# A change to a kernel

A Trainium2 kernel in Tile. Each change is traced through the code before it is run; then its result is given, and at the end why.

## The inputs

From the reference program:

~~~python
D_MODEL = 1024
BATCH = 1
SEQ = 256
DEPTH = 1
CHUNK = 64
Q_BLOCK = 128
FOX_HEAD_DIM = 128
N_FOX_HEADS = D_MODEL // FOX_HEAD_DIM
FOX_WIDTH = N_FOX_HEADS * FOX_HEAD_DIM
SGU_GROUP_DIM = 128
N_SGU_GROUPS = D_MODEL // SGU_GROUP_DIM
SGU_WIDTH = N_SGU_GROUPS * SGU_GROUP_DIM
SGU_LEN = 128
D_FF = 4 * D_MODEL
RMS_EPS = 1e-6
LN_EPS = 1e-5
COL_Q = 0
COL_K = COL_Q + FOX_WIDTH
COL_V = COL_K + FOX_WIDTH
COL_F = COL_V + FOX_WIDTH
COL_U = COL_F + N_FOX_HEADS
COL_SV = COL_U + SGU_WIDTH
COL_GA = COL_SV + SGU_WIDTH
COL_GB = COL_GA + D_MODEL
IN_WIDTH = COL_GB + D_MODEL
kernel_name = "fox_gmlp_gated_macaron_block"
_drawn_inputs = setup_inputs
def setup_inputs(seed: int = 0) -> dict:
    key = jax.random.key(seed)
    ks = jax.random.split(key, 24)
    L, D, F = DEPTH, D_MODEL, D_FF
    nrm = lambda k, shape, fan_in: jax.random.normal(k, shape, jnp.float32) * (fan_in ** -0.5)
    gain = lambda k, shape: 1.0 + 0.05 * jax.random.normal(k, shape, jnp.float32)
    return {
        "x": jax.random.normal(ks[0], (BATCH, SEQ, D), jnp.float32),
        "ffn1_pre_g": gain(ks[1], (L, D)),
        "ffn1_w_gate": nrm(ks[2], (L, D, F), D),
        "ffn1_w_up": nrm(ks[3], (L, D, F), D),
        "ffn1_w_down": nrm(ks[4], (L, F, D), F),
        "ffn1_post_g": gain(ks[5], (L, D)),
        "mix_pre_g": gain(ks[6], (L, D)),
        "w_in": nrm(ks[7], (L, D, IN_WIDTH), D),
        "b_forget": jax.random.uniform(ks[8], (L, N_FOX_HEADS), jnp.float32, 2.0, 6.0),
        "sgu_ln_g": gain(ks[9], (L, SGU_WIDTH)),
        "sgu_ln_b": 0.02 * jax.random.normal(ks[10], (L, SGU_WIDTH), jnp.float32),
        "sgu_w_s": nrm(ks[11], (L, N_SGU_GROUPS, SGU_LEN, SGU_LEN), SGU_LEN),
        "sgu_b_s": 1.0 + 0.02 * jax.random.normal(ks[12], (L, N_SGU_GROUPS, SGU_LEN), jnp.float32),
        "w_out": nrm(ks[13], (L, D, D), D),
        "mix_post_g": gain(ks[14], (L, D)),
        "ffn2_pre_g": gain(ks[15], (L, D)),
        "ffn2_w_gate": nrm(ks[16], (L, D, F), D),
        "ffn2_w_up": nrm(ks[17], (L, D, F), D),
        "ffn2_w_down": nrm(ks[18], (L, F, D), F),
        "ffn2_post_g": gain(ks[19], (L, D)),
    }
def setup_inputs(seed=0):
    import zlib
    import numpy as np
    out = dict(_drawn_inputs(seed))
    spreads = {}
    factors = {'sgu_ln_g': 2.715, 'sgu_ln_b': 6.899, 'sgu_b_s': 5.957, 'ffn2_post_g': 3.609}
    for name, (base, spread) in spreads.items():
        noise = np.random.default_rng([zlib.crc32(name.encode()), seed]).standard_normal(out[name].shape)
        drawn = base * np.exp(spread * noise) if base else spread * noise
        out[name] = __import__('jax').numpy.asarray(drawn.astype(out[name].dtype))
    for name, factor in factors.items():
        out[name] = (out[name] * factor).astype(out[name].dtype)
    return out
~~~

## The kernel

This version passes the check below. Lines that stand in the diff are not repeated here, as marked.

~~~python
from contextlib import ExitStack
import numpy as np
import concourse.bass as bass
import concourse.tile as tile
from concourse import mybir
from concourse._compat import with_exitstack
F32 = mybir.dt.float32
F32R = mybir.dt.float32r
AF = mybir.ActivationFunctionType
ALU = mybir.AluOpType
AX = mybir.AxisListType
PSUM = bass.MemoryType.PSUM
P = 128
D = 1024
T = 256
NT = T // P
FF = 4096
NF = FF // P
KT = D // P
H = 8
HD = 128
# ... lines 22 to 41 stand in the diff
        return psum.tile([P, 512], F32, tag="ps", name=name)
    def mid_tile(shape, name):
        return mid.tile(shape, F32, tag="m", name=name)
    x = const.tile([P, NT, D], F32, name="x")
    for t in range(NT):
        nc.sync.dma_start(out=x[:, t, :], in_=a["x"][t])
    xT = const.tile([P, KT, NT, 2, P], F32R, name="xT")
    ident = const.tile([P, P], F32, name="ident")
    power = const.tile([P, 4], F32, name="power")
    nc.vector.memset(power, -0.5)
    def gain(name, by=D):
        g = gains.tile([P, D], F32, tag="g", name=f"g_{name}")
        for c in range(0, D, by):
            nc.sync.dma_start(out=g[:, c:c + by], in_=a[name][:, c:c + by].broadcast_to([P, by]))
        return g
    def split(hi, lo, src):
        return [nc.scalar.copy(out=hi, in_=src),
                nc.vector.tensor_tensor(out=lo, in0=src, in1=hi.bitcast(F32), op=ALU.subtract)]
    def in_order(instructions):
        last = {}
        for i in instructions:
            if i.ins.engine in last:
                tc.add_manual_dep(i.ins, last[i.ins.engine], mybir.DependencyInfo(
                    mybir.DependencyClass.NoSync, mybir.DependencyReason.DATA), reason="in_order")
            last[i.ins.engine] = i.ins.name
    def load(src, name, parts=1):
        raw = raws.tile([P, 2048], F32, tag="raw", name=f"raw_{name}")
        for c in range(0, 2048, 2048 // parts):
# ... lines 70 to 89 stand in the diff
    def tick():
        now = [e for e in pending if e[0] <= 1]
        pending[:] = [e for e in pending if e[0] > 1]
        for e in pending:
            e[0] -= 1
        for e in now:
            e[1]()
    def square_sum(srcs, name, vector=None):
        ms = small.tile([P, 2], F32, tag="ms", name=f"ms_{name}")
        for c, src in enumerate(srcs):
            if vector is not None and c == 1:
                junk = mid_tile([P, 512], f"junk_{name}{c}")
                vector.append(nc.vector.scalar_tensor_tensor(out=junk, in0=src, scalar=1.0 / D, in1=src, op0=ALU.mult,
                                                             op1=ALU.mult, accum_out=ms[:, c:c + 1]))
                continue
            junk = small.tile([P, 512], mybir.dt.bfloat16, tag="junk", name=f"junk_{name}{c}", bufs=1)
            nc.scalar.activation(out=junk, in_=src, func=AF.Square, scale=1.0 / 32.0, accum_out=ms[:, c:c + 1])
        return ms
    def rstd(ms, name, trace=None):
        r = small.tile([P, 1], F32, tag="r", name=f"r_{name}")
        done = [nc.gpsimd.tensor_scalar(out=r, in0=ms[:, 0:1], scalar1=ms[:, 1:2], scalar2=RMS_EPS, op0=ALU.add,
                                        op1=ALU.add),
                nc.gpsimd.tensor_tensor(out=r, in0=r, in1=power[:, 0:1], op=ALU.pow)]
        if trace is not None:
            trace.extend(done)
        return r
    def halves(v):
        return [v[:, c * 512:(c + 1) * 512] for c in range(2)]
    def to_xT(t, c, src, name):
        ps = bank(f"tp_{name}{t}{c}")
        for i in range(4):
            nc.tensor.transpose(out=ps[:, i * P:(i + 1) * P], in_=src[:, i * P:(i + 1) * P], identity=ident)
        dst = xT[:, c * 4:c * 4 + 4, t]
        return split(dst[:, :, 0, :], dst[:, :, 1, :], ps.rearrange("p (k c) -> p k c", c=P))
    def normed(t, c, r, g, name):
        hn = mid_tile([P, 512], f"hn_{name}{t}{c}")
        return hn, nc.vector.scalar_tensor_tensor(out=hn, in0=halves(x[:, t])[c], scalar=r, in1=g[c], op0=ALU.mult,
                                                  op1=ALU.mult)
    def pre_norm(t, g, name):
        r = rstd(square_sum(halves(x[:, t]), f"{name}{t}"), f"{name}{t}")
        hs = [normed(t, c, r, halves(g), name)[0] for c in range(2)]
        def go():
            for c in range(2):
                to_xT(t, c, hs[c], name)
        return go
    def post_norm(t, ys, g, half, name):
        ms = square_sum(ys, f"{name}{t}")
        ygs = []
        for c in range(2):
            yg = mid_tile([P, 512], f"yg_{name}{t}{c}")
            nc.vector.scalar_tensor_tensor(out=yg, in0=ys[c], scalar=half, in1=halves(g)[c], op0=ALU.mult, op1=ALU.mult)
            ygs.append(yg)
        r = rstd(ms, f"{name}{t}")
        for xc, yg in zip(halves(x[:, t]), ygs):
            nc.vector.scalar_tensor_tensor(out=xc, in0=yg, scalar=r, in1=xc, op0=ALU.mult, op1=ALU.add)
    def wide(ps, lhs):
        top = ps.rearrange("p (t a c) -> p t a c", a=2, c=P)[:, :, 0, :]
        for k in range(KT):
            hi, lo = lhs(k)
            nc.tensor.matmul(ps, lhsT=hi, rhs=xT[:, k], start=k == 0, stop=False, skip_group_check=True)
            nc.tensor.matmul(top, lhsT=lo, rhs=xT[:, k, :, 0, :], start=False, stop=k == KT - 1, skip_group_check=True)
    def wide_sum(ps, name, scale=1.0):
        pv = ps.rearrange("p (t a c) -> p t a c", a=2, c=P)
        n = pv.shape[1]
        low = mid_tile([P, n, P], f"low_{name}")
        nc.scalar.activation(out=low, in_=pv[:, :, 1, :], func=AF.Copy, scale=scale)
        s = mid_tile([P, n, P], f"s_{name}")
        if scale == 1.0:
            nc.vector.tensor_tensor(out=s, in0=pv[:, :, 0, :], in1=low, op=ALU.add)
# ... lines 159 to 290 stand in the diff
        wf = small.tile([P, KT, H], F32, tag="wf", name="wf", bufs=1)
# ... lines 292 to 304 stand in the diff
            nc.vector.tensor_copy(out=idr[:, 1], in_=mask)
            nc.vector.tensor_tensor(out=pick, in0=ident[0:64, 0:H], in1=ident[0:64, 32:32 + H], op=ALU.add)
            nc.vector.tensor_copy(out=cs, in_=zero[0:64].unsqueeze(2).broadcast_to([64, 3, P]))
        later(FORGET, lambda: forget_gates(wfs, bf, zero, cs))
        return cs, idr, pick
    def forget_gates(wfs, bf, zero, cs):
        fps = bank("fps")
        for k in range(KT):
            nc.tensor.matmul(fps, lhsT=wfs[:, k, :], rhs=xT[:, k], start=k == 0, stop=k == KT - 1)
        fv = fps.rearrange("p (t a c) -> p t a c", t=NT, a=2)
        fl = mid_tile([H, NT, P], "fl")
        fa = mid_tile([H, NT, P], "fa")
        nc.scalar.activation(out=fa, in_=fv[0:H, :, 1], func=AF.Identity, bias=bf)
        nc.vector.tensor_tensor(out=fl, in0=fv[0:H, :, 0], in1=fa, op=ALU.add)
        for part in range(2):
            fa = mid_tile([H, NT, P], f"fa{part}")
            nc.scalar.copy(out=fa, in_=fv[32:32 + H, :, part])
            nc.vector.tensor_tensor(out=fl, in0=fl, in1=fa, op=ALU.add)
        fa = mid_tile([H, NT, P], "fabs")
        nc.vector.scalar_tensor_tensor(out=fa, in0=fl, scalar=-1.0, in1=fl, op0=ALU.mult, op1=ALU.max)
        nc.scalar.activation(out=fa, in_=fa, func=AF.Exp, scale=-1.0)
        nc.scalar.activation(out=fa, in_=fa, func=AF.Ln, bias=1.0)
        nc.vector.tensor_scalar(out=fl, in0=fl, scalar1=-1.0, scalar2=0.0, op0=ALU.mult, op1=ALU.max)
        nc.vector.tensor_tensor(out=fl, in0=fl, in1=fa, op=ALU.add)
        cc = mid_tile([H, NT, P], "cc")
        fl, cf = [v.rearrange("p t c -> p (t c)") for v in (fl, cc)]
        nc.vector.tensor_tensor_scan(out=cf, data0=fl, data1=zero[0:H].broadcast_to([H, NT * P]), initial=0.0,
                                     op0=ALU.add, op1=ALU.add)
        nc.scalar.copy(out=cs[0:H, 0:2], in_=cc)
        nc.vector.tensor_tensor(out=cs[32:32 + H, 0:2], in0=cc, in1=cs[0:H, 0:2].bitcast(F32), op=ALU.subtract)
# ... lines 335 to 349 stand in the diff
                tick()
        return oA
    def scores(h, qk, v, oA, cs, idr, pick):
        q, k = qk
        S = bank(f"S{h}")
        sts = [S[:, 0:128], S[:, 128:384]]
        nc.tensor.matmul(S[:, 0:384], lhsT=pick[:, h:h + 1].broadcast_to([64, P]), rhs=cs, start=True, stop=False,
                         skip_group_check=True)
        nc.tensor.matmul(S[:, 0:256], lhsT=idr[:, 0, :], rhs=idr[:, 1:2, :].broadcast_to([P, 2, P]), start=False,
                         stop=False, skip_group_check=True)
        nc.tensor.matmul(sts[0], lhsT=q[:, 0, :], rhs=k[:, 0, :], start=False, stop=True, skip_group_check=True)
        nc.tensor.matmul(S[:, 128:256], lhsT=q[:, 1, :], rhs=k[:, 1, :], start=False, stop=True, skip_group_check=True)
        nc.tensor.matmul(S[:, 256:384], lhsT=q[:, 1, :], rhs=k[:, 0, :], start=False, stop=True, skip_group_check=True)
        nmx = small.tile([P, NT], F32, tag="nmx", name=f"nmx{h}")
        sm = small.tile([P, NT], F32, tag="sm", name=f"sm{h}")
        pr = mid_tile([P, 384], f"p{h}")
        for t in range(NT):
            nc.vector.tensor_reduce(out=nmx[:, t:t + 1], in_=sts[t], axis=AX.X, op=ALU.max, negate=True)
            nc.scalar.activation(out=pr[:, t * P:t * P + (t + 1) * P], in_=sts[t], func=AF.Exp,
                                 bias=nmx[:, t:t + 1], accum_out=sm[:, t:t + 1])
        rs = small.tile([P, NT], F32, tag="rs", name=f"rs{h}")
        nc.vector.reciprocal(out=rs, in_=sm)
        hc = slice(h * P, (h + 1) * P)
        def turn():
            tp = bank(f"pT{h}")
            for j in range(3):
                js = slice(j * P, (j + 1) * P)
                nc.tensor.transpose(out=tp[:, js], in_=pr[:, js], identity=ident)
            pT = mid_tile([P, 3, P], f"pT{h}")
            nc.scalar.copy(out=pT, in_=tp[:, 0:384].rearrange("p (j c) -> p j c", c=P))
            later(1, lambda: values(pT))
        def values(pT):
            O = bank(f"O{h}")
            nc.tensor.matmul(O[:, 0:P], lhsT=pT[:, 0, :], rhs=v[:, 0, hc], start=True, stop=True, skip_group_check=True)
            nc.tensor.matmul(O[:, P:2 * P], lhsT=pT[:, 1, :], rhs=v[:, 1, hc], start=True, stop=False, skip_group_check=True)
            nc.tensor.matmul(O[:, P:2 * P], lhsT=pT[:, 2, :], rhs=v[:, 0, hc], start=False, stop=True, skip_group_check=True)
            for t in range(NT):
                nc.vector.tensor_scalar_mul(oA[:, t, hc], O[:, t * P:(t + 1) * P], rs[:, t:t + 1])
        later(TURN, turn)
    def mixer(turn_in):
        v = big.tile([P, NT, D], F32, tag="b", name="v")
        def v_done(t, c, ps):
# ... lines 392 to 400 stand in the diff
        bs = const.tile([P, H], F32, name="bs")
        nc.sync.dma_start(out=bs, in_=a["b_s"])
        lng, lnb = gain("sgu_ln_g"), gain("sgu_ln_b")
        vn = big.tile([P, NT, D], F32, tag="b", name="vn")
        def sv_done(t, c, ps):
            g = vn[:, t, c * 512:(c + 1) * 512]
            nc.scalar.activation(out=g, in_=ps, func=AF.Gelu)
            st = small.tile([P, 4, 6], F32, tag="st", name=f"st{t}{c}")
            mv = small.tile([P, 4, 2], F32, tag="mv", name=f"mv{t}{c}")
            for i in range(4):
                nc.vector.bn_stats(out=st[:, i, :], in_=g[:, i * P:(i + 1) * P])
                nc.vector.bn_aggr(out=mv[:, i, :], in_=st[:, i, :])
            rl = small.tile([P, 4], F32, tag="rl", name=f"rl{t}{c}")
            nc.vector.tensor_scalar_add(rl, mv[:, :, 1], LN_EPS)
            nc.gpsimd.tensor_tensor(out=rl, in0=rl, in1=power, op=ALU.pow)
            for i in range(4):
                gi = g[:, i * P:(i + 1) * P]
                cc = slice(c * 512 + i * P, c * 512 + (i + 1) * P)
                nc.vector.scalar_tensor_tensor(out=gi, in0=gi, scalar=mv[:, i, 0:1], in1=lng[:, cc],
# ... lines 420 to 426 stand in the diff
            def mix():
                mx = bank(f"mx{t}{c}")
                for i in range(4):
                    g = c * 4 + i
                    nc.tensor.matmul(mx[:, i * P:(i + 1) * P], lhsT=ws[:, g, :], rhs=vn[:, t, g * P:(g + 1) * P],
                                     start=True, stop=True)
                for i in range(4):
                    g = c * 4 + i
                    gc = slice(g * P, (g + 1) * P)
# ... lines 436 to 448 stand in the diff
                to_xT(t, c, ms[t, c], "m")
        def gb_done(t, c, ps):
            cs = slice(c * 512, (c + 1) * 512)
            sg = mid_tile([P, 512], f"sgb{t}{c}")
            nc.scalar.activation(out=sg, in_=ps, func=AF.Sigmoid)
            nc.vector.tensor_tensor(out=sg, in0=u[:, t, cs], in1=sg, op=ALU.mult)
            nc.vector.tensor_tensor(out=sg, in0=oA[:, t, cs], in1=sg, op=ALU.add)
# ... lines 456 to 462 stand in the diff
            ys[t, c] = ps
            if (t, c) == (0, 0):
                turn_m(1)
            if c == 1:
                post_norm(t, [ys[t, 0], ys[t, 1]], gp, 1.0, "pm")
# ... lines 468 to 474 stand in the diff
    warm = bank("warm")
    for _ in range(WARM):
# ... lines 477 to 483 stand in the diff
    hn = {}
    def norm_of(t, c):
        hn[t, c], i = normed(t, c, rs[t], g, "f1")
        trace.append(i)
# ... lines 488 to 503 stand in the diff
        if not gs:
# ... lines 505 to 526 stand in the diff
def kernel(**inputs):
    import concourse.bacc as bacc
    from concourse.bass_utils import run_bass_kernel_spmd
    i = {k: np.asarray(v) for k, v in inputs.items()}
    w = i["w_in"][0]
    d = D
    cols = {"q": 0, "k": d, "v": 2 * d, "f": 3 * d, "u": 3 * d + H, "sv": 4 * d + H, "ga": 5 * d + H, "gb": 6 * d + H}
    sec = {n: w[:, c:c + (H if n == "f" else d)] for n, c in cols.items()}
    mask = np.where(np.tril(np.ones((P, P), bool)), 0.0, -3e38).astype(np.float32)
    arrays = {
# ... lines 537 to 545 stand in the diff
        "w_o": _sec(i["w_out"][0]),
        "w_s": np.ascontiguousarray(i["sgu_w_s"][0].transpose(2, 0, 1)),
        "b_s": np.ascontiguousarray(i["sgu_b_s"][0].T),
        "b_forget": np.ascontiguousarray(i["b_forget"].reshape(H, 1)),
    }
    for n in ("v", "u", "sv", "ga", "gb"):
        arrays[f"w_{n}"] = _sec(sec[n])
    for n in ("ffn1_pre_g", "ffn1_post_g", "mix_pre_g", "mix_post_g", "ffn2_pre_g", "ffn2_post_g", "sgu_ln_g",
              "sgu_ln_b"):
        arrays[n] = np.ascontiguousarray(i[n].reshape(1, D))
    nc = bacc.Bacc("TRN2", target_bir_lowering=False, num_devices=1)
    feeds, aps = {}, {}
    for n, v in arrays.items():
        feeds[f"in_{n}"] = v
        aps[n] = nc.dram_tensor(f"in_{n}", v.shape, mybir.dt.from_np(v.dtype), kind="ExternalInput").ap()
    out = nc.dram_tensor("out_0", (NT, P, D), F32, kind="ExternalOutput").ap()
    with tile.TileContext(nc) as tc:
        block(tc, aps, out)
    r = run_bass_kernel_spmd(nc, [feeds], core_ids=[0])
    return r.results[0]["out_0"].reshape(1, T, D)
~~~

## The check

Each version is built for the chip and then run in the instruction-level simulator with its race detector on. The run must end, and the outputs must be finite and agree with the reference within bounds. A version can fail by a data race, a semaphore race, a deadlock, NaN or inf, wrong values, a read of memory that it has not written, or a refusal by the build. The simulator fills memory that was never written with NaN and refuses most reads of bytes that still belong to an earlier tile. Tile gives a tile its slot at its first write; tiles of one tag take their slots in the order in which the code first writes them, while other ready work may be reordered; a deadlock over slots is found when the kernel is built.

## Change 1, to the kernel above

~~~diff
--- before.py
+++ after.py
@@ -22,20 +22,25 @@
 RMS_EPS = 1e-6
 LN_EPS = 1e-5
 SCALE = 1.0 / float(np.sqrt(np.float32(HD)))
-DEFER = 10
+NB = 4
 KEEP = 2
-LEAD = 4
+HOLD = 2
 WARM = 14
 FORGET, SCORES, TURN = 5, 3, 3
+FAST1 = {(b, "u") for b in range(1, NB)}
+FAST2 = {(b, "u") for b in range(1, NB)}
+FASTM = set()
 @with_exitstack
 def block(ctx: ExitStack, tc: tile.TileContext, a: dict, out: bass.AP):
     nc = tc.nc
     const = ctx.enter_context(tc.tile_pool(name="const", bufs=1))
-    raws = ctx.enter_context(tc.tile_pool(name="raws", bufs=3))
-    wts = ctx.enter_context(tc.tile_pool(name="wts", bufs=11))
+    raws = ctx.enter_context(tc.tile_pool(name="raws", bufs=5))
+    wts = ctx.enter_context(tc.tile_pool(name="wts", bufs=4))
     gains = ctx.enter_context(tc.tile_pool(name="gains", bufs=2))
-    mid = ctx.enter_context(tc.tile_pool(name="mid", bufs=12))
+    mid = ctx.enter_context(tc.tile_pool(name="mid", bufs=10))
     big = ctx.enter_context(tc.tile_pool(name="big", bufs=3))
+    part = ctx.enter_context(tc.tile_pool(name="part", bufs=1))
+    aux = ctx.enter_context(tc.tile_pool(name="aux", bufs=1))
     small = ctx.enter_context(tc.tile_pool(name="small", bufs=4))
     psum = ctx.enter_context(tc.tile_pool(name="psum", bufs=8, space=PSUM))
     def bank(name):
@@ -70,20 +75,17 @@
             cs = slice(c, c + 2048 // parts)
             nc.sync.dma_start(out=raw[:, cs], in_=src[:, cs])
         return raw
-    def piece(raw, j, name, trace=None):
-        r = raw[:, j * 1024:(j + 1) * 1024]
-        hi = wts.tile([P, 1024], F32R, tag="hi", name=f"hi_{name}_{j}")
-        lo = wts.tile([P, 1024], F32R, tag="lo", name=f"lo_{name}_{j}")
-        done = split(hi, lo, r)
-        if trace is not None:
-            trace.extend(done)
+    def parts_of(raw, name, parts=1, trace=None):
+        hi = wts.tile([P, 2048], F32R, tag="hi", name=f"hi_{name}")
+        lo = wts.tile([P, 2048], F32R, tag="lo", name=f"lo_{name}")
+        for c in range(0, 2048, 2048 // parts):
+            cs = slice(c, c + 2048 // parts)
+            done = split(hi[:, cs], lo[:, cs], raw[:, cs])
+            if trace is not None:
+                trace.append(done)
         return hi, lo
-    def unit(src, name):
-        raw = load(src, name)
-        return [piece(raw, j, name) for j in range(2)]
-    def view(piece, **kw):
-        (k, n), = kw.items()
-        return [w.rearrange("p (k n) -> p k n", k=n) for w in piece]
+    def quarter(src, name):
+        return parts_of(load(src, name), name)
     pending = []
     def later(n, fn):
         pending.append([n, fn])
@@ -159,132 +161,189 @@
         else:
             nc.vector.scalar_tensor_tensor(out=s, in0=pv[:, :, 0, :], scalar=scale, in1=low, op0=ALU.mult, op1=ALU.add)
         return s
+    def proj(ps, t, w, kh, i, n):
+        for k in range(i * 4 // n, (i + 1) * 4 // n):
+            hi, lo = [v[:, k * 512:(k + 1) * 512] for v in w]
+            for q, (xs, v) in enumerate(((0, hi), (0, lo), (1, hi))):
+                nc.tensor.matmul(ps, lhsT=xT[:, kh * 4 + k, t, xs, :], rhs=v, start=kh == 0 and k == 0 and q == 0,
+                                 stop=kh == 1 and k == 3 and q == 2)
+    def section(src, name, done):
+        for c in range(2):
+            pss = [None, None]
+            for kh in range(2):
+                w = quarter(src[c, kh], f"{name}{c}{kh}")
+                for i in range(2):
+                    for t in range(NT):
+                        if pss[t] is None:
+                            pss[t] = bank(f"{name}{t}{c}")
+                        proj(pss[t], t, w, kh, i, 2)
+                    if kh == 1 and i == 1:
+                        for t in range(NT):
+                            done(t, c, pss[t])
+                    yield
+    def section_by_tile(src, name, done, first=None):
+        ws = {}
+        for t in range(NT):
+            for c in range(2):
+                for kh in range(2):
+                    if (c, kh) not in ws:
+                        ws[c, kh] = first if first and (c, kh) == (0, 0) else quarter(src[c, kh], f"{name}{c}{kh}")
+                ps = bank(f"{name}{t}{c}")
+                for kh in range(2):
+                    proj(ps, t, ws[c, kh], kh, 0, 1)
+                    if kh == 1:
+                        done(t, c, ps)
+                    yield
+    def sums(name):
+        kept = big.tile([P, NT, 2, 512], F32, tag="b", name=f"kept_{name}")
+        for t in range(NT):
+            for c in range(2):
+                hi, lo = [xT[:, c * 4:c * 4 + 4, t, i, :].bitcast(F32) for i in range(2)]
+                nc.vector.tensor_tensor(out=kept[:, t, c].rearrange("p (k c) -> p k c", c=P), in0=hi, in1=lo, op=ALU.add)
+        a11, a12, a21, a22 = [kept[:, i, j] for i in range(2) for j in range(2)]
+        parts = part.tile([P, 4, 4, 2, P], F32R, tag="p", name=f"parts_{name}")
+        v = []
+        for i, (p, q, op) in enumerate(((a21, a22, ALU.subtract), (0, a11, ALU.subtract), (a11, a21, ALU.subtract),
+                                        (a12, 1, ALU.add))):
+            p, q = [v[z] if isinstance(z, int) else z for z in (p, q)]
+            v.append(mid_tile([P, 512], f"sum_{name}{i}"))
+            nc.vector.tensor_tensor(out=v[i], in0=p, in1=q, op=op)
+            split(parts[:, i, :, 0, :], parts[:, i, :, 1, :], v[i].rearrange("p (k c) -> p k c", c=P))
+        return parts
+    def fast(src, name, parts, done):
+        b11, b12, b22, b21 = [load(src[c, kh], f"{name}{c}{kh}") for c, kh in ((0, 0), (1, 0), (1, 1), (0, 1))]
+        def lhs_x(kh, t):
+            return lambda k, xs: xT[:, kh * 4 + k, t, xs, :]
+        def lhs_s(i):
+            return lambda k, xs: parts[:, i, k, xs, :]
+        def product(ps, lhs, raw, nm, start):
+            w = parts_of(raw, f"{name}{nm}")
+            for k in range(4):
+                hi, lo = [z[:, k * 512:(k + 1) * 512] for z in w]
+                for q, (xs, z) in enumerate(((0, hi), (0, lo), (1, hi))):
+                    nc.tensor.matmul(ps, lhsT=lhs(k, xs), rhs=z, start=start and k == 0 and q == 0,
+                                     stop=k == 3 and q == 2, skip_group_check=True)
+        def add(out, p, q):
+            nc.vector.tensor_tensor(out=out, in0=p, in1=q, op=ALU.add)
+        def mixed(nm, p, q, op):
+            o = mid_tile([P, 512], f"{name}{nm}")
+            nc.vector.tensor_tensor(out=o, in0=p, in1=q, op=op)
+            return o
+        a = bank(f"{name}A")
+        product(a, lhs_x(0, 0), b11, "p1", True)
+        p1 = mid_tile([P, 512], f"{name}p1")
+        nc.scalar.copy(out=p1, in_=a)
+        yield
+        add(b11, b11, b12)
+        t2 = raws.tile([P, 2048], F32, tag="raw", name=f"raw_{name}t2")
+        add(t2, b11, b22)
+        b = bank(f"{name}B")
+        product(b, lhs_s(1), t2, "p6", True)
+        u2 = mixed("u2", b, p1, ALU.add)
+        yield
+        product(a, lhs_x(1, 0), b21, "p2", False)
+        done(0, 0, a)
+        yield
+        c = bank(f"{name}C")
+        product(c, lhs_s(0), b11, "p5", True)
+        w = mixed("w", c, u2, ALU.subtract)
+        yield
+        add(b12, b12, b22)
+        d = bank(f"{name}D")
+        product(d, lhs_s(2), b12, "p7", True)
+        done(1, 1, mixed("y11", w, d, ALU.subtract))
+        yield
+        product(c, lhs_s(3), b22, "p3", False)
+        done(0, 1, mixed("y01", c, u2, ALU.subtract))
+        yield
+        add(t2, t2, b21)
+        product(d, lhs_x(1, 1), t2, "p4", False)
+        done(1, 0, mixed("y10", d, u2, ALU.add))
+        yield
     marks = {}
-    def swiglu(gate, up, hT, name):
-        g = wide_sum(gate, f"g{name}")
-        sg = mid_tile([P, NT, P], f"sg{name}")
-        nc.scalar.activation(out=sg, in_=g, func=AF.Silu)
-        u = wide_sum(up, f"u{name}")
-        nc.vector.tensor_tensor(out=u, in0=sg, in1=u, op=ALU.mult)
-        return split(hT[:, :, 0, :], hT[:, :, 1, :], u)[1]
-    def ffn(n, lead, done, turned=None):
-        gu, dn = a[f"gu{n}"], a[f"dn{n}"]
-        hTs, ys, downs = {}, {}, {}
-        def hT_of(f):
-            if f not in hTs:
-                hT4 = big.tile([P, 4, NT, 2, P], F32R, tag="b", name=f"hT{n}_{f}")
-                for i in range(4):
-                    hTs[f + i] = (hT4[:, i], hT4)
-            return hTs[f]
-        def gate_up(f, pieces):
-            pss = [bank(f"g{n}_{f}"), bank(f"u{n}_{f}")]
-            for m in range(2):
-                def lhs(k):
-                    return [w[:, k % 4, m * P:(m + 1) * P] for w in view(pieces[k // 4], k=4)]
-                wide(pss[m], lhs)
-            marks[n, f] = swiglu(pss[0], pss[1], hT_of(f)[0], f"{n}_{f}")
-        def gate_up_of(f, pieces, t, between):
-            nm = f"{n}_{f}_{t}"
-            ps = bank(f"gu{nm}")
-            for i in range(2):
-                if i == 1 and between:
-                    between()
-                for k in range(KT):
-                    hi, lo = [w[:, k % 4, :] for w in view(pieces[f + i][k // 4], k=4)]
-                    for q, (xs, w) in enumerate(((0, hi), (0, lo), (1, hi))):
-                        nc.tensor.matmul(ps[:, i * 256:(i + 1) * 256], lhsT=xT[:, k, t, xs, :], rhs=w,
-                                         start=k == 0 and q == 0, stop=k == KT - 1 and q == 2, skip_group_check=True)
-            pv = ps.rearrange("p (i m c) -> p i m c", i=2, m=2)
-            sg = mid_tile([P, 2, P], f"sg{nm}")
-            nc.scalar.activation(out=sg, in_=pv[:, :, 0], func=AF.Silu)
-            nc.vector.tensor_tensor(out=sg, in0=pv[:, :, 1], in1=sg, op=ALU.mult)
-            def turn():
-                hp = bank(f"hp{nm}")
-                for i in range(2):
-                    nc.tensor.transpose(out=hp[:, i * P:(i + 1) * P], in_=sg[:, i], identity=ident)
-                h2 = hT_of(f)[1][:, f % 4:f % 4 + 2, t]
-                split(h2[:, :, 0, :], h2[:, :, 1, :], hp[:, 0:256].rearrange("p (i c) -> p i c", i=2))
-            return turn
+    def ffn(n, quick, done, before=None, after=None, first=None):
+        gs, us, dn = a[f"g{n}"], a[f"u{n}"], a[f"dn{n}"]
+        hTs, ys, downs, sgs = {}, {}, {}, {}
         def down(f, t, cs=(0, 1)):
             if f not in downs:
-                downs[f], downs[f + 1] = unit(dn[f // 2], f"d{n}_{f}")
+                w = quarter(dn[f // 2], f"d{n}_{f}")
+                for i in range(2):
+                    downs[f + i] = [v[:, i * 1024:(i + 1) * 1024] for v in w]
             if t not in ys:
                 ys[t] = [bank(f"y{n}_{t}{c}") for c in range(2)]
             hi, lo = downs[f]
-            hT = hTs[f][0]
             for q, (xs, w) in enumerate(((0, hi), (0, lo), (1, hi))):
                 for c in cs:
-                    nc.tensor.matmul(ys[t][c], lhsT=hT[:, t, xs, :], rhs=w[:, c * 512:(c + 1) * 512],
+                    nc.tensor.matmul(ys[t][c], lhsT=hTs[f // 4][:, f % 4, t, xs, :], rhs=w[:, c * 512:(c + 1) * 512],
                                      start=f == 0 and q == 0, stop=f == NF - 1 and q == 2)
-        if lead:
-            pieces = [None] * lead
-            turns = []
-            for t in range(NT):
-                for f in range(0, lead, 2):
-                    if t == 0:
-                        for i in range(2):
-                            pieces[f + i] = unit(gu[f + i], f"g{n}_{f + i}")
-                    turns.append(gate_up_of(f, pieces, t, (t, f) == (0, lead - 2) and (lambda: turned(1))))
-                    if len(turns) > 1:
-                        turns[-2]()
-        late = []
-        nxt = 0
-        for f in range(lead, NF):
-            gate_up(f, first if (n, f) == (1, 0) else unit(gu[f], f"g{n}_{f}"))
-            if f == lead and lead:
-                turns[-1]()
-            while nxt < f:
-                down(nxt, 0)
-                if nxt < NF - DEFER:
-                    down(nxt, 1)
+        def gate_done(b):
+            def go(t, c, y):
+                sg = mid_tile([P, 512], f"sg{n}_{b}{t}{c}")
+                nc.scalar.activation(out=sg, in_=y, func=AF.Silu)
+                sgs[t, c] = sg
+            return go
+        def up_done(b):
+            def go(t, c, y):
+                h = sgs[t, c]
+                nc.vector.tensor_tensor(out=h, in0=y, in1=h, op=ALU.mult)
+                def turn():
+                    f4 = 2 * b + c
+                    if f4 not in hTs:
+                        hTs[f4] = big.tile([P, 4, NT, 2, P], F32R, tag="b", name=f"hT{n}_{f4}")
+                    ps = bank(f"hp{n}_{b}{t}{c}")
+                    for i in range(4):
+                        nc.tensor.transpose(out=ps[:, i * P:(i + 1) * P], in_=h[:, i * P:(i + 1) * P], identity=ident)
+                    marks[n, f4] = split(hTs[f4][:, :, t, 0, :], hTs[f4][:, :, t, 1, :],
+                                         ps.rearrange("p (i c) -> p i c", c=P))[1]
+                later(2, turn)
+            return go
+        side, parts = [], []
+        for b in range(NB):
+            steps = []
+            for src, kind, fn in ((gs[b], "g", gate_done(b)), (us[b], "u", up_done(b))):
+                nm = f"{kind}{n}_{b}"
+                if (b, kind) == (0, "g"):
+                    steps.append((section_by_tile(src, nm, fn, first), 8))
+                elif (b, kind) in quick:
+                    steps.append((fast(src, nm, parts[0], fn), 7))
                 else:
-                    late.append(nxt)
-                nxt += 1
-        late.append(NF - 1)
-        down(late[0], 1)
-        down(late[1], 1)
-        down(NF - 1, 0)
+                    steps.append((section(src, nm, fn), 8))
+            total = sum(k for _, k in steps)
+            keep = HOLD if b == NB - 1 else 0
+            had, gone, at = len(side) - keep, 0, 0
+            for gen, _ in steps:
+                for _ in gen:
+                    at += 1
+                    if b == 0 and at == 2 and before:
+                        before()
+                    if b == 0 and at == 9 and quick:
+                        parts.append(sums(f"f{n}"))
+                    tick()
+                    while had > 0 and gone < had * at // total:
+                        f = side.pop(0)
+                        down(f, 0)
+                        down(f, 1)
+                        gone += 1
+            side += range(8 * b, 8 * b + 8)
+        for f in side[:HOLD]:
+            down(f, 0)
+            down(f, 1)
+            tick()
+        late = side[HOLD:]
+        for f in late:
+            down(f, 0)
         done(0, ys[0])
-        for e in late[2:-KEEP]:
-            down(e, 1)
-        if n == 1:
-            turned(0)
+        for f in late[:-KEEP]:
+            down(f, 1)
+        if after:
+            after()
         for c in range(2):
-            for e in late[-KEEP:]:
-                down(e, 1, (c,))
+            for f in late[-KEEP:]:
+                down(f, 1, (c,))
         done(1, ys[1])
-    def proj(ps, t, pieces, ks):
-        for k in ks:
-            hi, lo = [w[:, k % 2, :] for w in view(pieces[k // 2], k=2)]
-            for q, (xs, w) in enumerate(((0, hi), (0, lo), (1, hi))):
-                nc.tensor.matmul(ps, lhsT=xT[:, k, t, xs, :], rhs=w, start=k == 0 and q == 0,
-                                 stop=k == KT - 1 and q == 2)
-    def chunk(src, name, c):
-        return unit(src[c, 0], f"{name}{c}a") + unit(src[c, 1], f"{name}{c}b")
-    def section(src, name, done):
-        for c in range(2):
-            pieces = chunk(src, name, c)
-            pss = [bank(f"{name}{t}{c}") for t in range(NT)]
-            for j in range(4):
-                for t in range(NT):
-                    proj(pss[t], t, pieces, (2 * j, 2 * j + 1))
-                if j < 3:
-                    tick()
-            for t in range(NT):
-                done(t, c, pss[t])
+    def run(gen):
+        for _ in gen:
             tick()
-    def section_by_tile(src, name, done):
-        chunks = {}
-        for t in range(NT):
-            for c in range(2):
-                if c not in chunks:
-                    chunks[c] = chunk(src, name, c)
-                ps = bank(f"{name}{t}{c}")
-                proj(ps, t, chunks[c], range(0, 4))
-                tick()
-                proj(ps, t, chunks[c], range(4, 8))
-                done(t, c, ps)
-                tick()
     def forget():
         mask = const.tile([P, P], F32, name="mask")
         nc.sync.dma_start(out=mask, in_=a["mask"])
@@ -292,13 +351,13 @@
         nc.sync.dma_start(out=wf, in_=a["w_f"])
         bf = small.tile([H, 1], F32, tag="bf", name="bf", bufs=1)
         nc.sync.dma_start(out=bf, in_=a["b_forget"])
-        wfs = wts.tile([P, KT, P], F32R, tag="hi", name="wfs")
+        wfs = aux.tile([P, KT, P], F32R, tag="aux", name="wfs")
         idr = const.tile([P, 2, P], F32R, name="idr")
         zero = const.tile([P, 1], F32, name="zero")
         pick = const.tile([2 * 32, H], F32R, name="pick")
         cs = small.tile([64, 3, P], F32R, tag="cs", name="cs", bufs=1)
         nc.vector.memset(zero, 0.0)
-        with tc.issue_after(marks[1, 24].ins):
+        with tc.issue_after(marks[1, 6].ins):
             nc.vector.tensor_copy(out=wfs, in_=zero.unsqueeze(2).broadcast_to([P, KT, P]))
             split(wfs[:, :, 0:H], wfs[:, :, 32:32 + H], wf)
             nc.vector.tensor_copy(out=idr[:, 0], in_=ident)
@@ -335,15 +394,13 @@
         nc.vector.tensor_copy(out=cs[:, 2], in_=cs[:, 0].bitcast(F32))
     def attention(v, cs, idr, pick):
         oA = big.tile([P, NT, D], F32, tag="b", name="oA")
-        pieces = []
         for h in range(H):
-            if h % 2 == 0:
-                pieces = unit(a["w_qk"][h // 2, 0], f"qk{h}a") + unit(a["w_qk"][h // 2, 1], f"qk{h}b")
+            w = quarter(a["w_qk"][h // 2, h % 2], f"qk{h}")
             qk = []
             for m in range(2):
                 ps = bank(f"qk{h}{m}")
-                hl = view(pieces[2 * (h % 2) + m], k=KT)
-                wide(ps, lambda k: [w[:, k, :] for w in hl])
+                hl = [z[:, m * 1024:(m + 1) * 1024].rearrange("p (k n) -> p k n", k=KT) for z in w]
+                wide(ps, lambda k: [z[:, k, :] for z in hl])
                 qk.append(wide_sum(ps, f"qk{h}{m}", SCALE if m == 0 else 1.0))
                 if m == 1:
                     later(SCORES, lambda h=h, qk=qk: scores(h, qk, v, oA, cs, idr, pick))
@@ -392,9 +449,12 @@
             nc.scalar.copy(out=v[:, t, c * 512:(c + 1) * 512], in_=ps)
         later(3, turn_in[1])
         kept = forget()
-        section_by_tile(a["w_v"], "v", v_done)
+        run(section_by_tile(a["w_v"], "v", v_done))
+        parts = sums("mx") if FASTM else None
+        def columns(src, name, done):
+            run(fast(src, name, parts, done) if name in FASTM else section(src, name, done))
         oA = attention(v, *kept)
-        ws = raws.tile([P, H, P], F32, tag="raw", name="ws")
+        ws = aux.tile([P, H, P], F32, tag="aux", name="ws")
         nc.vector.memset(ws[64:128, :, 0:64], 0.0)
         nc.sync.dma_start(out=ws[0:64], in_=a["w_s"][0:64])
         nc.sync.dma_start(out=ws[64:128, :, 64:128], in_=a["w_s"][64:128, :, 64:128])
@@ -420,7 +480,7 @@
                                                op0=ALU.subtract, op1=ALU.mult)
                 nc.vector.scalar_tensor_tensor(out=gi, in0=gi, scalar=rl[:, i:i + 1], in1=lnb[:, cc],
                                                op0=ALU.mult, op1=ALU.add)
-        section(a["w_sv"], "sv", sv_done)
+        columns(a["w_sv"], "sv", sv_done)
         u = big.tile([P, NT, D], F32, tag="b", name="u")
         def u_done(t, c, ps):
             nc.scalar.activation(out=u[:, t, c * 512:(c + 1) * 512], in_=ps, func=AF.Gelu)
@@ -436,13 +496,13 @@
                     nc.vector.scalar_tensor_tensor(out=u[:, t, gc], in0=mx[:, i * P:(i + 1) * P], scalar=bs[:, g:g + 1],
                                                    in1=u[:, t, gc], op0=ALU.add, op1=ALU.mult)
             later(2 + t, mix)
-        section(a["w_u"], "u", u_done)
+        columns(a["w_u"], "u", u_done)
         def ga_done(t, c, ps):
             oc = oA[:, t, c * 512:(c + 1) * 512]
             sg = mid_tile([P, 512], f"sga{t}{c}")
             nc.scalar.activation(out=sg, in_=ps, func=AF.Sigmoid)
             nc.vector.tensor_tensor(out=oc, in0=oc, in1=sg, op=ALU.mult)
-        section(a["w_ga"], "ga", ga_done)
+        columns(a["w_ga"], "ga", ga_done)
         ms = {}
         def turn_m(t):
             for c in range(2):
@@ -456,7 +516,7 @@
             ms[t, c] = sg
             if (t, c) == (1, 0):
                 turn_m(0)
-        section_by_tile(a["w_gb"], "gb", gb_done)
+        run(section_by_tile(a["w_gb"], "gb", gb_done))
         gp, gn = gain("mix_post_g"), gain("ffn2_pre_g")
         ys, turn = {}, {}
         def wo_done(t, c, ps):
@@ -468,7 +528,7 @@
                 turn[t] = pre_norm(t, gn, "f2")
                 if t == 0:
                     later(4, turn[0])
-        section_by_tile(a["w_o"], "wo", wo_done)
+        run(section_by_tile(a["w_o"], "wo", wo_done))
         return turn
     idle = const.tile([P, 512], mybir.dt.bfloat16, name="idle")
     nc.vector.memset(idle, 0.0)
@@ -477,7 +537,7 @@
         nc.tensor.matmul(warm, lhsT=idle[:, 0:P], rhs=idle, start=True, stop=True)
     g = halves(gain("ffn1_pre_g", 512))
     nc.sync.dma_start(out=ident, in_=a["ident"])
-    trace, rs, first = [], [], []
+    trace, rs = [], []
     for t in range(NT):
         ms = square_sum(halves(x[:, t]), f"f1{t}", vector=trace)
         rs.append(rstd(ms, f"f1{t}", trace))
@@ -488,16 +548,18 @@
     def turn_of(t, c):
         trace.extend(to_xT(t, c, hn[t, c], "f1"))
     norm_of(0, 0)
+    norm_of(0, 1)
     norm_of(1, 0)
-    norm_of(0, 1)
     norm_of(1, 1)
+    raw = load(a["g1"][0][0, 0], "g1_0", 2)
+    splits = []
     turn_of(0, 0)
+    first = parts_of(raw, "g1_0", 2, splits)
+    trace.extend(splits[0])
+    turn_of(0, 1)
+    trace.extend(splits[1])
     turn_of(1, 0)
-    raw = load(a["gu1"][0], "g1_0", 2)
-    first.append(piece(raw, 0, "g1_0", trace))
-    turn_of(0, 1)
     turn_of(1, 1)
-    first.append(piece(raw, 1, "g1_0", trace))
     in_order(trace)
     turn, gs = {}, []
     def done1(t, y):
@@ -505,22 +567,21 @@
             gs.extend([gain("ffn1_post_g"), gain("mix_pre_g")])
         post_norm(t, y, gs[0], 0.5, "p1")
         turn[t] = pre_norm(t, gs[1], "mx")
-    ffn(1, 0, done1, lambda t: turn[t]())
+    ffn(1, FAST1, done1, after=lambda: turn[0](), first=first)
     turn = mixer(turn)
     gp2 = gain("ffn2_post_g")
     def done2(t, y):
         post_norm(t, y, gp2, 0.5, "p2")
         for c in range(2):
             nc.sync.dma_start(out=out[t, :, c * 512:(c + 1) * 512], in_=x[:, t, c * 512:(c + 1) * 512])
-    ffn(2, LEAD, done2, lambda t: turn[t]())
-def _gu(gate, up):
-    w = np.stack([gate, up]).reshape(2, KT, P, NF, P)
-    return np.ascontiguousarray(w.transpose(3, 2, 1, 0, 4)).reshape(NF, P, 2048)
+    ffn(2, FAST2, done2, before=lambda: turn[1]())
 def _dn(w):
     return np.ascontiguousarray(w.reshape(NF // 2, 2, P, D).transpose(0, 2, 1, 3)).reshape(NF // 2, P, 2048)
 def _sec(w):
     w = w.reshape(2, 4, P, 2, 512)
     return np.ascontiguousarray(w.transpose(3, 0, 2, 1, 4)).reshape(2, 2, P, 2048)
+def _blocks(w):
+    return np.stack([_sec(w[:, b * 1024:(b + 1) * 1024]) for b in range(NB)])
 def _qk(q, k):
     w = np.stack([q, k]).reshape(2, KT, P, H, HD)
     return np.ascontiguousarray(w.transpose(3, 2, 0, 1, 4)).reshape(H // 2, 2, P, 2048)
@@ -537,9 +598,11 @@
         "x": np.ascontiguousarray(i["x"].reshape(NT, P, D)),
         "ident": np.eye(P, dtype=np.float32),
         "mask": mask,
-        "gu1": _gu(i["ffn1_w_gate"][0], i["ffn1_w_up"][0]),
+        "g1": _blocks(i["ffn1_w_gate"][0]),
+        "u1": _blocks(i["ffn1_w_up"][0]),
         "dn1": _dn(i["ffn1_w_down"][0]),
-        "gu2": _gu(i["ffn2_w_gate"][0], i["ffn2_w_up"][0]),
+        "g2": _blocks(i["ffn2_w_gate"][0]),
+        "u2": _blocks(i["ffn2_w_up"][0]),
         "dn2": _dn(i["ffn2_w_down"][0]),
         "w_qk": _qk(sec["q"], sec["k"]),
         "w_f": np.ascontiguousarray(sec["f"].reshape(KT, P, H).transpose(1, 0, 2)),
~~~

### Trace

1. Hunks in order.
- Constants: `NB=4`, `HOLD=2`, fast path for the up blocks b=1..3 of both FFNs. Pools: raws 3→5, wts 11→4 (tiles now 2048 wide), mid 12→10, new `part` and `aux`.
- `parts_of`/`quarter` replace `piece`/`unit`: tags `hi`, `lo`, [P,2048] F32R.
- New generators `proj`, `section`, `section_by_tile`; `sums` (tags b, p, m); `fast` (raw, hi/lo, four banks); `ffn` rewritten with delayed `turn` and a `side` list.
- `wfs` moves to aux; `issue_after(marks[1, 6])`.
- attention: one `quarter` per head.
- mixer: `run(...)`, `ws` to aux, `columns` (FASTM empty, so `section`).
- Prologue: `first = parts_of(raw, ...)`, new trace order.
- Host: `_blocks` gives g/u arrays [NB,2,2,P,2048].

2. SBUF bytes per partition.
- const: x 8192, xT 8·2·2·128·4=16384, ident 512, mask 512, idr 1024, idle 1024, power/zero/pick/bs about 128: 27776.
- raws 5·8192=40960; wts 2·4·8192=65536; gains 8192; mid 10·2048=20480; big 3·8192=24576; part 4·4·2·128·4=16384; aux 4096.
- small: junk 1024, cs 1536, wf 256, st 512, the rest about 1000: about 4350.
- Total about 212350; 208 KiB is 212992. The old version: 27776+24576+90112+8192+24576+24576+4350=204158. The margin is about 600 bytes, and the Trainium skill, SBUF — State Buffer, gives the 208 KiB only as approximate. Hidden tiles could tip it; a refusal is possible, not shown.

3. Algebra of `fast`. With A rows t, halves kh: s0=a21−a22, s1=s0−a11, s2=a11−a21, s3=a12+s1. B: b11, b12, b22, b21.
- p1=a11b11; a adds a12b21: C11 correct.
- u2=s1(b11+b12+b22)+p1. p5=s0(b11+b12); w=p5−u2; p7=s2(b12+b22); y11=w−p7.
- Let S=b11+b12+b22. s0(b11+b12)−s1S=−s0b22+a11S. Minus p1: −s0b22+a11(b12+b22). Minus p7: −a21b22+a22b22+a21b12+a21b22 = a21b12+a22b22. Correct.
- y01=p5+s3b22−u2 = −s0b22+a11(b12+b22)+a12b22+s0b22−a11b22 = a11b12+a12b22. Correct.
- y10=p7+a22(S+b21)+u2: u2=s0S−a11(b12+b22); plus p7 gives s0S−a21(b12+b22)=a21b11−a22S; plus the p4 term gives a21b11+a22b21. Correct.
- Banks a, c, d reopen with `start=False` after a read; each holds one group, bits still set. The Trainium skill, PSUM — Partial Sum Buffer, allows a synchronised read in mid-group. Each `mixed` has one PSUM input. The in-place `add(b11, ...)` follows the split's read of `b11`, which Tile orders.

4. Is xT complete before it is read? ffn2, b=0, `section_by_tile`: steps 1–4 are t=0, 5–8 are t=1; `before()` at step 2 writes t=1. `turn[0]` was set by `later(4)` at wo step 4, with ticks at steps 4,5,6,7: it fires at step 7. `sums` at `at == 9` sees both. ffn1 has both from the prologue. Mixer `later(3, turn_in[1])` fires at tick 3, before t=1 at step 5.

5. Is `hTs` present when `down` runs? In `section`, done(·,1) comes at step 8; `later(2)`: the tick of that step lowers it to 1, the next tick fires. In b=1, at=1 the tick precedes the `while`; `8*1//15=0`. All turns of block 0 are traced by then. For `fast`, done order is (0,0) step 3, (1,1) step 5, (0,1) step 6, (1,0) step 7; the last turn fires at at=1 of the next block. After b=3: side = [22,23,24..31], since `had=6`; the HOLD loop runs down(22), tick (fires turn (1,0)), down(23). `late`=24..31 is covered, `stop` lands on f=31 for both t. `marks[1, 6]` exists (b=3, c=0).

6. Tag `b`, 3 slots: do allocations close a cycle? Order of first writes in ffn1: `kept` (b=0, at 9, released after `sums`), hT0 (at 13), hT1 (b=1, at 1).
- b=1: up steps are at 9..15. done(0,0) at 11, turn at 12 writes hT2; done(1,1) at 13, turn at 14 writes hT3.
- Downs by `8*at//15`: at 8 gives 4, so f=0..3 traced and hT0 is free. At 12: live hT1, hT2. At 14: hT3 is third; hT1 remains until at 15. Three live, it fits.
- b=2: hT2 free at 8, hT4 at 12, hT5 at 14 with hT3, hT4: three.
- b=3: `6*at//15`: f=16..19 done at at=10; hT6 at 12 with hT5; hT7 at 14: three again.
- ffn2: `kept` arrives after v, oA, vn, u have been read. In the mixer those four on 3 slots need v released before `u`; the delayed `values` of head 7 fire within about 7 ticks of the sv section's 8. Head 7: `later(3)` then ticks: attention 1, sv 1, sv 2 fires scores; turn at sv 5, values at sv 6. Closed.

7. PSUM, 8 banks. From b=1 `ys` holds 4 until the end; 4 remain.
- `section`: two banks per c; released at `done`. Turn banks are short. Peak 4 or fewer.
- `fast`: a (steps 1–3), b (step 2 only), c (4–6), d (5–7). Turn of (0,0) after step 4: c plus hp. After step 6: d plus hp. After 7: hp. At most 3 held. Slots come from the free pool, so long-lived `ys` do not block rotation.

8. Tags hi/lo, 4 slots. `section_by_tile` keeps four quarters live: (0,0),(0,1),(1,0),(1,1), all through t=1. Exactly 4; no `down` at b=0 since side is empty. (0,0) frees after step 5, before the next section. Previous down quarters are finished with reads traced earlier. In b≥1: one section quarter plus one down quarter, live across f, f+1: 2–3. In the tail, `late` = 24..31 are loaded in the `down(f, 0)` loop: quarters 12,13,14,15, all kept for `down(f, 1)`: 4, and quarter 11 (f=22,23) is done before. It fits exactly.

9. Tag raw, 5 slots. `fast` holds b11, b12, b22, b21 and t2 at step 2: five. A down quarter between steps needs a sixth? b=1: fast step k is at=8+k. Downs: at 10 gives 5 (f=4, new quarter dn[2]), after step 2. Live then: b11 (read step 4), b12 (5), b22 (6), b21 (steps 3 and 7: `add(t2, t2, b21)`), t2 (7). All five are live. First-write order for the tag is code order: raw of dn[2] follows t2, nothing in `fast` allocates raw later, so it can wait until b11 frees at step 4. That needs step 4's `parts_of` to get hi/lo slots.

10. Follow it. Tag `hi` writes are in code order: hi of d1_4 (traced after step 2) is first written before hi of p2 and p5. hi d1_4's write is `split(..., raw)` and needs the raw load, which needs a free raw slot. b11's slot frees only after b11's last read, the split into hi/lo of p5, which by tag order comes after hi d1_4's write; so do the splits of b12, b22, b21 and t2 for p7, p3, p2 and p4. Check of the count: at 8, `64//15=4` (f=0..3); at 9, `72//15=4`; at 10, `80//15=5`, so f=4 is popped, `4 not in downs`, `quarter(dn[2])`. The cycle stands: raw d1_4 waits on b11's release, b11 on hi p5, hi p5 on hi d1_4, hi d1_4 on raw d1_4.

11. Remaining places: aux `wfs` is released after forget_gates, before `ws`; mid with 10 slots holds 4 `sgs`, p1, u2, w and a y, within range. Prologue `splits` entries are lists, extended properly.

12. Weighing. The raw/hi cycle of step 10 is independent of schedule and should be found at build. The SBUF total lies just under the limit, so a space refusal is possible and would come earlier, but it is not shown. Algebra and bank counts close. The forecast is a deadlock over slots.

Verdict before the run: it deadlocks (chance of passing: 10 in 100).

### Result

The version deadlocked.

~~~text
DeadlockException: Deadlock detected!
Tile g_sgu_ln_g_2703 (needed by I-2704, InstDMACopy from kernel.py::60) is waiting for a slot of tag 'g' of pool 'gains' (bufs=2); all of that tag's slots are held by g_ffn1_post_g_1837, g_mix_pre_g_1839.
Tile raw_d1_4_725 (needed by I-726, InstDMACopy from kernel.py::76) is waiting for a slot of tag 'raw' of pool 'raws' (bufs=5); all of that tag's slots are held by raw_u1_100_676, raw_u1_101_682, raw_u1_110_678, raw_u1_111_680, raw_u1_1t2_704.
If the tiles on a line above must be live at the same time, raise bufs= for their tag or give some of them another tag.
  line 625, in kernel: with tile.TileContext(nc) as tc:
~~~

## Trying a fix

Step 10 found it: `raw_d1_4_725` needs a sixth slot beside `raw_u1_100_676`, `101_682`, `110_678`, `111_680` and `1t2_704`. `g_sgu_ln_g_2703` merely waits downstream. Six raws exceed the space margin, so `b21`, unread before step 3, should be loaded there.

~~~diff
--- before.py
+++ after.py
@@ -212,5 +212,5 @@
         return parts
     def fast(src, name, parts, done):
-        b11, b12, b22, b21 = [load(src[c, kh], f"{name}{c}{kh}") for c, kh in ((0, 0), (1, 0), (1, 1), (0, 1))]
+        b11, b12, b22 = [load(src[c, kh], f"{name}{c}{kh}") for c, kh in ((0, 0), (1, 0), (1, 1))]
         def lhs_x(kh, t):
             return lambda k, xs: xT[:, kh * 4 + k, t, xs, :]
@@ -242,4 +242,5 @@
         u2 = mixed("u2", b, p1, ALU.add)
         yield
+        b21 = load(src[0, 1], f"{name}01")
         product(a, lhs_x(1, 0), b21, "p2", False)
         done(0, 0, a)
~~~

After step 2 four raws and the down quarter fill five slots; that quarter's split frees one for `b21`. No new down quarter comes until step 6 in blocks 1 and 2, or step 5 in block 3, after `b11` is free. The `g` line should vanish with the stall. Slot counts elsewhere close in code order. The SBUF total near 208 KiB, unchanged by the patch, is the main remaining risk. Chance of passing: 84 in 100.

The patched version passed the check.

The pass confirms that the slots of `raw` no longer close a cycle and that the `gains` wait went with it; the patched version was not run on a chip. The patch cures the fault: the waiting load really gets a slot. It gives up the early load of `b21` beside the other three, and keeps the fast product whole. The pass also answers the doubt about space. The printed code shows no other place to mend.

## Why change 1 failed

The rule that decides the case is the one stated with the check: tiles of one tag are first written in code order. Here each of the five tiles that hold the slots of `raw` frees its slot only after its split for a later product (`b21` for p2, `b11` for p5, `b12` for p7, `b22` for p3, `t2` for p4), whose `hi` tile comes after the `hi` tile of `d1_4` in that order. That tile is written from `raw_d1_4_725`, which is the tile waiting for the slot.

Before the change, each tile made by `load` was read only by the splits of `piece`, and no other tile of tag `raw` was first written between its load and those splits. No tile made by `load` was then kept for a later product. The tile `ws`, which had tag `raw` too, was kept for `mix`, but it left two of the three slots to the loads.

On a chip. The build stops while the instructions are being ordered, so no program exists and nothing reaches a chip.

The trace in hindsight. Steps 9 and 10 decided it, and both hold: 64//15=4, 72//15=4 and 80//15=5.

Step 1 calls `proj` a new generator. It is a plain function without a `yield`, and one of that name stood in the kernel before; nothing in the forecast rests on this.

Step 2 is loose on `small`: `st` takes 4·6·4 = 96 bytes, so four slots come to 384, not 512, without further padding. The margin of about 600 bytes was an estimate. The doubt about space is settled, since the patched version passed with no pool line changed. Step 4 and the mixer part of step 6 hold.

To carry over. When code keeps several tiles of one tag live, as a generator does across a `yield`, count those tiles plus any tile of that tag that is first written meanwhile, by the caller too, against `bufs`. If the count exceeds it, check whether each release that could serve the waiting tile depends on that tile, through data or through the first-write order of any tag.
